# A change to a kernel

A Trainium2 kernel in Tile. Each change is traced through the code before it is run; then its result is given, and at the end why.

## The inputs

From the reference program:

~~~python
D_MODEL = 2048
BATCH = 1
SEQ = 256
DEPTH = 1
HEAD_DIM = 128
MIX_WIDTH = D_MODEL
FOURIER_WIDTH = MIX_WIDTH // 4
ATTN_WIDTH = MIX_WIDTH - FOURIER_WIDTH
N_Q_HEADS = ATTN_WIDTH // HEAD_DIM
GQA_GROUP = 3
N_KV_HEADS = N_Q_HEADS // GQA_GROUP
KV_WIDTH = N_KV_HEADS * HEAD_DIM
FOURIER_GROUP_DIM = 128
N_FOURIER_GROUPS = FOURIER_WIDTH // FOURIER_GROUP_DIM
IN_WIDTH = ATTN_WIDTH + 2 * KV_WIDTH + FOURIER_WIDTH
WINDOW = 128
BLOCK = 128
D_FF = ((8 * D_MODEL // 3 + 127) // 128) * 128
CONV_WIDTH = 3
EPS = 1e-6
NEG_INF = -1e30
kernel_name = "hybrid_window_gqa_fnet_convffn_block"
_drawn_inputs = setup_inputs
def setup_inputs(seed: int = 0) -> dict:
    key = jax.random.key(seed)
    ks = jax.random.split(key, 16)
    f32 = jnp.float32
    x = jax.random.normal(ks[0], (BATCH, SEQ, D_MODEL), f32)
    norm1_g = 1.0 + 0.02 * jax.random.normal(ks[1], (D_MODEL,), f32)
    w_in = jax.random.normal(ks[2], (D_MODEL, IN_WIDTH), f32) * D_MODEL ** -0.5
    sink = 0.5 * jax.random.normal(ks[3], (N_Q_HEADS,), f32)
    w_fourier = jax.random.normal(ks[4], (N_FOURIER_GROUPS, FOURIER_GROUP_DIM, FOURIER_GROUP_DIM), f32) * FOURIER_GROUP_DIM ** -0.5
    attn_out_g = 1.0 + 0.02 * jax.random.normal(ks[5], (ATTN_WIDTH,), f32)
    fourier_out_g = 1.0 + 0.02 * jax.random.normal(ks[6], (FOURIER_WIDTH,), f32)
    w_out = jax.random.normal(ks[7], (MIX_WIDTH, D_MODEL), f32) * MIX_WIDTH ** -0.5
    norm2_g = 1.0 + 0.02 * jax.random.normal(ks[8], (D_MODEL,), f32)
    w_up = jax.random.normal(ks[9], (D_MODEL, 2 * D_FF), f32) * D_MODEL ** -0.5
    dw_w = jax.random.normal(ks[10], (CONV_WIDTH, 1, D_FF), f32) * CONV_WIDTH ** -0.5
    dw_b = 0.02 * jax.random.normal(ks[11], (D_FF,), f32)
    w_down = jax.random.normal(ks[12], (D_FF, D_MODEL), f32) * D_FF ** -0.5
    normf_g = 1.0 + 0.02 * jax.random.normal(ks[13], (D_MODEL,), f32)
    return {"x": x, "norm1_g": norm1_g, "w_in": w_in, "sink": sink, "w_fourier": w_fourier,
            "attn_out_g": attn_out_g, "fourier_out_g": fourier_out_g, "w_out": w_out,
            "norm2_g": norm2_g, "w_up": w_up, "dw_w": dw_w, "dw_b": dw_b, "w_down": w_down,
            "normf_g": normf_g}
def setup_inputs(seed=0):
    import zlib
    import numpy as np
    out = dict(_drawn_inputs(seed))
    spreads = {}
    factors = {'attn_out_g': 4.24,
     'fourier_out_g': 7.13,
     'norm2_g': 4.707,
     'dw_b': 6.794,
     'normf_g': 2.775}
    for name, (base, spread) in spreads.items():
        noise = np.random.default_rng([zlib.crc32(name.encode()), seed]).standard_normal(out[name].shape)
        drawn = base * np.exp(spread * noise) if base else spread * noise
        out[name] = __import__('jax').numpy.asarray(drawn.astype(out[name].dtype))
    for name, factor in factors.items():
        out[name] = (out[name] * factor).astype(out[name].dtype)
    return out
~~~

## The kernel

This version passes the check below. Parts that the changes do not touch are left out, as marked.

~~~python
from contextlib import ExitStack
import concourse.bass as bass
import concourse.tile as tile
from concourse import mybir
from concourse._compat import with_exitstack
from concourse.masks import make_identity
F32 = mybir.dt.float32
F32R = mybir.dt.float32r
AF = mybir.ActivationFunctionType
ALU = mybir.AluOpType
P = 128
D = 2048
# ... lines 13 to 21 left out
DFF = 5504
NF = DFF // P
EPS = 1e-6
WINDOW = 128
FAR = 1e32
WARM = 7
U_HEAD, U_ROW = 16, 768
H = S // 2
N_POS = 3 * H
SHIFT = 16
PRODUCT_SHIFT = 28
V_G2, V_GA, V_GF, V_DW, V_DB, V_SINK = 0, 16, 28, 32, 161, 204
V_N = 216
class Joined:
    def __init__(self, a, b, n):
        self.parts, self.n = (a, b), n
    def __getitem__(self, key):
        s = key[1]
        if s.stop <= self.n:
            return self.parts[0][:, s]
        return self.parts[1][:, s.start - self.n : s.stop - self.n]
def slopes():
    def pow2(n):
        start = 2.0 ** (-8.0 / n)
        return [start ** (i + 1) for i in range(n)]
    return pow2(8) + pow2(16)[0::2][: NH - 8]
QK_ORDER = []
for _g in range(NKV):
    QK_ORDER += [("k", _g)] + [("q", _g * GQA + _i) for _i in range(GQA)]
FLIPS = range(NH - 1)
SOON = (NH - 3, NH - 2)
QK_FIRST = {n: (2, 2) if n in (8, 12) else (1, 0) for n in range(16)}
N_U, N_V, N_QK = 0, 4, 8
# ... lines 55 to 68 stand in the diff
            return (g, *divmod(j - first, n))
    return None
# ... lines 71 to 83 stand in the diff
    return items + [("last", c) for c in range(4)]
@with_exitstack
def block_kernel(
    ctx: ExitStack,
    tc: tile.TileContext,
    x: bass.AP,
    w_u_x: bass.AP,
    vecs: bass.AP,
    wf: bass.AP,
    w_in: bass.AP,
    w_out: bass.AP,
# ... lines 95 to 101 stand in the diff
    c_chan: bass.AP,
    c_rel: bass.AP,
    out: bass.AP,
):
    nc = tc.nc
    SL = slopes()
    ctx.enter_context(tc.manual_schedule())
    base = ctx.enter_context(tc.tile_pool(name="base", bufs=1))
    wp = ctx.enter_context(tc.tile_pool(name="wp", bufs=1))
    mm = ctx.enter_context(tc.tile_pool(name="mm", bufs=4, space=bass.MemoryType.PSUM))
    dn = ctx.enter_context(tc.tile_pool(name="dn", bufs=4, space=bass.MemoryType.PSUM))
    def f32(ap):
        return ap.bitcast(F32)
    def bank(pool, name):
        return pool.tile([P, 512], F32, tag=pool.name, name=name)
    units = [(w_u_x[i], 2048) for i in range(4)] + [(w_in[i], 2048) for i in range(20)]
    units += [(w_out[i], 2048) for i in range(16)]
    shifts = [(SHIFT, SHIFT)] * 8 + [(0, SHIFT)] * 16 + [(0, 0)] * 16
    n_front = len(units)
    items, up_index = ff_items(), {}
    for n, it in enumerate(items):
        if it[0] == "product":
            continue
        up_index[n] = len(units)
        if it[0] in ("gate", "val"):
# ... lines 127 to 136 stand in the diff
    def load(i):
        if i < len(units) and i not in raws:
            src, n = units[i]
            raws[i] = wp.tile([P, 2048], F32, tag="raw", name=f"raw{i}", bufs=RAW)
            nc.sync.dma_start(raws[i][:, 0:n], src)
    def parts_of(i):
        halves[i] = tuple(
            wp.tile([P, 2176], F32R, tag=h, name=f"{h}{i}", bufs=3)[:, s : s + 2048]
            for h, s in zip(("hi", "lo"), shifts[i])
        )
        return halves[i]
    def split_high(i, o=0, n=2048, tiles=parts_of):
        if i >= len(units):
            return
        if i not in halves:
            tiles(i)
        s = slice(o, min(o + n, units[i][1]))
        nc.scalar.activation(halves[i][0][:, s], raws[i][:, s], AF.Copy)
    def split_low(i, o=0, n=2048, reload=True):
        if i >= len(units):
            return
        hi, lo = halves[i]
        s = slice(o, min(o + n, units[i][1]))
        nc.vector.tensor_tensor(lo[:, s], raws[i][:, s], f32(hi[:, s]), ALU.subtract)
        if s.stop == units[i][1] and reload:
            load(i + RAW)
            load_more(i + RAW)
    def split(i):
        split_high(i)
# ... lines 166 to 225 left out
    ps = bank(dn, "ps_warm")
    for _ in range(WARM):
# ... lines 228 to 235 left out
    def rstd_of(ssq, width, name, n=2, r=None):
        var = base.tile([P, n], F32, tag="var" + name, name="var" + name)
        nc.vector.tensor_scalar(var, ssq, 1.0 / width, EPS, ALU.mult, ALU.add)
        if r is None:
# ... lines 240 to 242 left out
    def row_ssq(parts, t, c, b, name):
        junk = wp.tile([P, 512], F32, tag="junk", name=f"junk{name}{c}{b}")
        nc.scalar.activation(
            junk, t[:, b, :], AF.Square, accum_out=parts[:, b, c : c + 1]
        )
    rows = ctx.enter_context(tc.tile_pool(name="rows", bufs=1, space=bass.MemoryType.DRAM))
# ... lines 249 to 265 left out
        return d
    def blocks_in(d, t):
        nc.sync.dma_start(t, d.rearrange("(s f) i q r -> (f i) s (q r)", f=4))
    def moving_weights(hi, lo, n, kk, act, b, ps, first, last, q0=0):
        for q, k in enumerate(kk, q0):
            ah = act(k)[:, b * P : (b + 1) * P]
            al = act(k)[:, S + b * P : S + (b + 1) * P]
            wh, wl = hi[:, q * n : (q + 1) * n], lo[:, q * n : (q + 1) * n]
            nc.tensor.matmul(ps, ah, wh, start=first and q == q0, stop=False)
            nc.tensor.matmul(ps, al, wh, start=False, stop=False)
            nc.tensor.matmul(
                ps, ah, wl, start=False, stop=last and q == q0 + len(kk) - 1
            )
    def still_weights(hi, lo, ps, kk, first=(0, 0)):
        todo = [list(kk), list(kk)]
        order = [(i, todo[i].pop(0)) for i in range(2) for _ in range(first[i])]
        while todo[0] or todo[1]:
            order += [(i, todo[i].pop(0)) for i in range(2) if todo[i]]
        for n, (i, k) in enumerate(order):
            x = slice(0, S if i else 2 * S)
            nc.tensor.matmul(
                ps[:, x], (hi, lo)[i][:, k * P : (k + 1) * P], hk(k)[:, x],
                start=n == 0 and k == 0, stop=n == len(order) - 1 and k == NK - 1,
            )
    def hk(k):
        return hT[k // 4][:, k % 4, :]
    def step(i, ahead=2):
        if i + ahead == n_front + 1:
            split_high(i + ahead)
# ... lines 295 to 303 stand in the diff
        run(before, i)
        work(*halves.pop(i))
        run(beside, i)
        step(i)
        run(behind, i)
    for c in range(4):
        t = base.tile([P, 4, 512], F32R, tag=f"hT{c}", name=f"hT{c}")
        hT.append(t)
    ps_u = [bank(mm, f"ps_u{b}") for b in range(2)]
    for k in range(NK):
        c, q = k // 4, k % 4
        if q == 0:
            hi, lo = (t.rearrange("p (k c) -> p k c", k=4) for t in parts_of(c))
        n = 1 if c < 2 else 2
        if k in (0, 2):
            nc.vector.tensor_copy(hi[:, q, :], u_part(k, 0, FW)[:, 0, :])
        split_scaled(hk(k), u_part(k, FW, S)[:, 0, :], g1[:, k : k + 1])
        if q % n == 0:
            w, h = u_part(k, 0, FW, n), hi[:, q : q + n, :]
            if k not in (0, 2):
                nc.scalar.activation(h, w, AF.Copy)
            nc.vector.tensor_tensor(lo[:, q : q + n, :], w, f32(h), ALU.subtract)
        if k < 4:
            for p, w in enumerate([hi, hi, lo]):
                for b in range(2):
                    o = p % 2 * S + b * P
                    nc.tensor.matmul(
                        ps_u[b], hk(k)[:, o : o + P], w[:, q, :],
                        start=k == 0 and p == 0, stop=False,
                    )
        else:
            for b in range(2):
                moving_weights(
                    *halves[c], 512, [k], hk, b, ps_u[b], False, k == NK - 1, q0=q
                )
        if q == 3:
            del halves[c]
# ... lines 341 to 371 left out
    def row_parts(name):
        return [
            ph.tile([P, 2, FW], F32R, tag=f"{name}_{p}", name=f"{name}_{p}")
# ... lines 375 to 385 left out
    def fold_back():
        t = folded.pop("turned")
# ... lines 388 to 392 left out
    def fold():
        back = folded.pop("back")
# ... lines 395 to 399 left out
    def fold_low():
        for q in range(2):
            nc.vector.tensor_tensor(u_lo[:, q, :], folded.pop(q), f32(u_hi[:, q, :]), ALU.subtract)
# ... lines 403 to 408 left out
    def token_row_in():
        row_in(held.pop("row"), r1b)
# ... lines 411 to 417 left out
    at(behind, 4, token_row_out)
    at(behind, 5, query_scales)
    at(behind, 6, fold)
    at(beside, 7, fold_low)
    cat = {}
    def feature_out(ps, slot, g, sq, first):
        t = cat_pool.tile([P, 512], F32R, tag="cat", name=f"cat{slot}")
        one = sq
        if not first:
            one = wp.tile([P, 512], F32, tag="junk", name=f"sq{slot}")[:, 0:S]
        nc.scalar.activation(one, ps, AF.Square)
        split_scaled(t, ps, g)
        cat[slot] = t
        if not first:
# ... lines 432 to 436 left out
        w = ph.tile([P, S], F32, tag="add", name=f"sums_{part}", bufs=2)
# ... lines 438 to 454 left out
    held = {}
    def fourier_positions():
# ... lines 457 to 459 left out
        cos, last, od, sin = pos[:, 0:H], pos[:, H : H + 1], pos[:, 2 * H - odd : 2 * H], pos[:, 2 * H :]
        nc.scalar.activation(pos_s[:, H:], cos, AF.Copy)
        nc.scalar.activation(pos_s[:, H - 1 : H], last, AF.Copy)
# ... lines 463 to 467 left out
        for src, (hi, lo) in (
            (chan, (chan_parts[:, 0, :], chan_parts[:, 1, :])), (wfs, wfs_parts)
        ):
            nc.vector.tensor_copy(hi, src)
            nc.vector.tensor_tensor(lo, src, f32(hi), ALU.subtract)
    def fourier_weights():
        for part in range(2):
            ps = held["g", part] = bank(dn, f"ps_g{part}")
# ... lines 476 to 480 left out
    def fourier_weights_out():
        for part in range(2):
            nc.scalar.activation(Gs[part], held.pop(("g", part)), AF.Copy)
    us = {}
    def fourier_rows(g):
        ps = held["f", g] = bank(dn, f"ps_f{g}")
# ... lines 487 to 497 left out
    def fourier_rows_out(g):
        ps = held.pop(("f", g))
# ... lines 500 to 508 left out
    def fourier_channels(g):
        ps = held["y", g] = bank(dn, f"ps_y{g}")
# ... lines 511 to 515 left out
    def fourier_channels_copy(g):
        h, ps = ph.tile([P, S], F32, tag="tmp", name=f"yh{g}", bufs=2), held.pop(("y", g))
# ... lines 518 to 523 left out
    def fourier_channels_join(g):
        h = held.pop(("h", g))
# ... lines 526 to 531 left out
    def fourier_channels_out(g):
        feature_out(held.pop(("y", g)), NH + g, vcol(V_GF + g), sq_f, g == 0)
# ... lines 534 to 542 left out
    at(before, 6, fourier_weights)
    at(beside, 6, fourier_weights_out)
    at(beside, 8, lambda: rows_out(v_hi, v_lo, ps_v))
    for g in range(NG):
        at(before, 9, fourier_rows, g)
        at(beside, 9 + g // 2, fourier_rows_out, g)
    at(behind, 8, distances)
    def fourier_channels_steps():
        for g in range(NG):
            i = 10 + g
            at(before, i, fourier_channels, g)
            at(beside, i, fourier_channels_copy, g)
            at(behind, i, fourier_channels_join, g)
            at(beside, i + 1, fourier_channels_out, g)
        at(behind, N_OUT + 1, total_scale, sq_f, "f", FW)
    ps_v = [bank(mm, f"ps_v{b}") for b in range(2)]
    for c in range(4):
        def work(hi, lo):
            for b in range(2):
                moving_weights(
# ... lines 563 to 567 left out
    def qk_out(kind, h, ps):
        tmp = ph.tile([P, S], F32, tag="tmp", name=f"tmp_{kind}{h}", bufs=2)
        nc.scalar.activation(tmp, ps[:, S : 2 * S], AF.Copy)
        add = ph.tile([P, S], F32, tag="add", name=f"add_{kind}{h}", bufs=2)
        nc.vector.tensor_tensor(add, ps[:, 0:S], tmp, ALU.add)
        if kind == "k":
            nc.vector.tensor_tensor(add, add, r1b, ALU.mult)
        st["add", kind, h] = add
    def qk_parts(kind, h):
        add = st.pop(("add", kind, h))
        t = ph.tile([P, 512], F32R, tag=f"{kind}T", name=f"{kind}T{h}", bufs=2)
        if kind == "k":
# ... lines 580 to 583 left out
        qk_sb[kind, h] = t
    def scores(h):
        ps = st["s", h] = bank(dn, f"ps_s{h}")
        qT, kT = qk_sb.pop(("q", h)), qk_sb["k", h // GQA]
# ... lines 588 to 596 left out
    def scores_out(h):
        ps = st.pop(("s", h))
# ... lines 599 to 628 left out
    def turn(h):
        ps = st["t", h] = bank(dn, f"ps_t{h}")
        sc = st.pop(("sc", h))[0]
# ... lines 632 to 638 left out
    def turn_out(h):
        ps = st.pop(("t", h))
# ... lines 641 to 647 left out
    def flip_out(h):
        sc = st.pop(("sc", h))[0]
# ... lines 650 to 652 left out
    def flip_in(h):
        t = ph.tile([P, 512], F32, tag="sc", name=f"flop{h}", bufs=4)
        t = st["t", h] = t.rearrange("p (s c) -> p s c", s=2)
        blocks_in(st.pop(("d", h)), t)
    def flip_parts(h):
        t = st.pop(("t", h)).rearrange("p s (q b j) -> p s b q j", q=4, b=2)
# ... lines 659 to 662 left out
        hi, lo = (x.rearrange("p (s b q j) -> p s b q j", s=2, b=2, q=4) for x in pt)
# ... lines 664 to 667 left out
    def values(h):
        g = h // GQA
        pt = st.pop(("p", h))
        ps = st["o", h] = bank(dn, f"ps_o{h}")
# ... lines 672 to 680 left out
    def values_out(h):
        feature_out(st.pop(("o", h))[:, 0:S], h, vcol(V_GA + h), sq_a, h == 0)
# ... lines 683 to 685 left out
    for i in range(N_QK, N_OUT + 8):
        heads = {i - s: h for (kind, h), s in slot_of.items() if kind == "q"}
        new = [kh for kh, s in slot_of.items() if i - s == 1]
        for n, h in sorted(heads.items()):
            if n == values_at(h):
                at(before, i, values, h)
        if 4 in heads and heads[4] not in FLIPS:
            at(before, i, turn, heads[4])
        if 2 in heads:
            at(before, i, scores, heads[2])
        for kind, h in new:
            at(beside, i, lambda k=kind, h=h: qk_out(k, h, st.pop(("ps", k, h))))
        for n, h in sorted(heads.items()):
            if n == values_at(h) - 1 and h in FLIPS:
                at(beside, i, flip_parts, h)
        for kind, h in new:
            at(beside, i, qk_parts, kind, h)
        for n, h in sorted(heads.items()):
# ... lines 704 to 713 left out
        if 2 in heads:
            at(behind, i, exps, heads[2])
    fourier_channels_steps()
    for n, (kind, h) in enumerate(QK_ORDER):
        def work(hi, lo):
            ps = st["ps", kind, h] = bank(mm, f"ps_{kind}{h}")
# ... lines 720 to 723 left out
    added = set()
# ... lines 725 to 750 left out
    def flip_x_in(c):
        t = turned_tiles(c)[1]
        t = st["x", c] = t.rearrange("p (k c) -> p k c", k=4)
        blocks_in(st.pop(("d", "x")), t)
    def flip_x_parts(c):
        x = st.pop(("x", c)).rearrange("p k (q b j) -> p k b q j", q=4, b=2)
# ... lines 757 to 768 left out
        hT2.append(t)
    at(behind, N_OUT + 5, total_scale, sq_a, "a", AW)
    ps_a = {}
    for n, (c, kq) in enumerate(OUT_ORDER):
        i = N_OUT + n
        def work(hi, lo):
            if kq == 0:
                ps_a[c] = [bank(mm, f"ps_a{c}{b}") for b in range(2)]
            if kq == 3:
                ps_a[c, "f"] = [bank(dn, f"ps_ff{c}{b}") for b in range(2)]
            ps = ps_a[c] if kq < 3 else ps_a[c, "f"]
            for b in range(2):
                moving_weights(
                    hi, lo, 512, range(4 * kq, 4 * kq + 4), cat.get, b, ps[b],
# ... lines 783 to 785 left out
        if kq >= 2:
            part = "a" if kq == 2 else "f"
            ps = ps_a[c] if kq < 3 else ps_a[c, "f"]
            last = c in added
# ... lines 790 to 793 left out
            at(behind if (c, kq) == (0, 2) else beside, i + 1, out_add, c, part, ps)
            if last:
                at(behind, i + 1, out_sums, c)
                at(behind, i + 1, flip_x_out, c)
# ... lines 798 to 800 left out
    assert not (before or beside or behind), (before, beside, behind)
    fp = ctx.enter_context(tc.tile_pool(name="fp", bufs=2))
    hT[:] = hT2
    r2b = fp.tile([P, S], F32, tag="r2b", name="r2b", bufs=1)
    parts = {}
    gate_out, sums_of, act = {}, {}, {}
    def own_tiles(i):
        halves[i] = tuple(
            fp.tile([P, 2048], F32R, tag="rawd", name=f"{h}{i}") for h in ("hi", "lo")
        )
    def shifted_tiles(i):
        own_tiles(i)
        hi, lo = halves[i]
        end = fp.tile([P, S], F32R, tag="cv", name=f"lo_end{i}")
        n = (NK - 1) * P
        halves[i] = hi, Joined(lo[:, SHIFT : SHIFT + n], end[:, SHIFT : SHIFT + P], n)
    def scaled_sum(ps, name):
        tmp = fp.tile([P, S], F32, tag="ftmp", name=f"ft_{name}")
        nc.scalar.activation(tmp, ps[:, S : 2 * S], AF.Copy)
        add = fp.tile([P, S], F32, tag="fadd", name=f"fa_{name}", bufs=3)
        nc.vector.tensor_tensor(add, ps[:, 0:S], tmp, ALU.add)
        nc.vector.tensor_tensor(add, add, r2b, ALU.mult)
        sums_of[name] = add
    def gate_conv(j):
        ga = sums_of.pop(f"g{j}")
        w = [vcol(V_DW + 3 * j + i) for i in range(3)]
        cv = fp.tile([P, S], F32, tag="cv", name=f"cv{j}")
        nc.scalar.activation(cv, ga, AF.Identity, bias=vcol(V_DB + j), scale=w[1])
        nc.vector.scalar_tensor_tensor(
            cv[:, 1:S], ga[:, 0 : S - 1], w[0], cv[:, 1:S], ALU.mult, ALU.add
        )
        nc.vector.scalar_tensor_tensor(
            cv[:, 0 : S - 1], ga[:, 1:S], w[2], cv[:, 0 : S - 1], ALU.mult, ALU.add
        )
        gate_out[j] = cv
    def gate_gelu(j):
        cv = gate_out[j]
# ... lines 838 to 847 stand in the diff
            nc.vector.tensor_tensor(va, va, ge, ALU.mult)
            sums_of[j] = va
            act[j] = act["pair"][:, q % 2, :]
            return
        g, half, q = group_of(j)
# ... lines 853 to 860 stand in the diff
    PLACE.update({"N5": (1, 1), "P6": (0, 0), "P7": (0, 1), "N3": (1, 0)})
    def block_of(g, name):
# ... lines 863 to 868 stand in the diff
        nc.scalar.activation(o[:, 0], a, AF.Copy)
# ... lines 870 to 875 stand in the diff
            tt(a11, a10, a11, ALU.subtract)
            tt(a10, a00, a10, ALU.subtract)
        else:
            tt(a00, a11, a00, ALU.subtract)
            tt(a01, a00, a01, ALU.add)
    ring, ring_tiles = [(g, c, w) for g in range(len(GROUPS)) for c in range(2) for w in "abdc"], {}
    ring_next = [0]
    def weights_of(g, c, w):
        n = c * 4 + "abcd".index(w)
        return w_down_two[n] if g == 0 else w_down[8 * (g - 1) + n]
    def ring_tile(g, tag, name, bufs):
        t = fp.tile([P, 2048], F32, tag=tag, name=name, bufs=bufs)
        return t[:, 0 : 512 * GROUPS[g][1]]
    def ring_load():
        if ring_next[0] < len(ring):
            key = ring[ring_next[0]]
            ring_next[0] += 1
            ring_tiles[key] = ring_tile(key[0], "rawd", "rawd%d%d%s" % key, 2)
            nc.sync.dma_start(ring_tiles[key], weights_of(*key))
    pending = []
    def split_product(g, c, p):
        raw = {w: ring_tiles.get((g, c, w)) for w in "abcd"}
        x = ring_tiles["x"]
        src = {"P1": raw["a"], "N3": raw["d"], "P7": raw["b"], "P2": raw["c"]}.get(p, x)
        hi, lo = (
            wp.tile([P, 2176], F32R, tag=h, name=f"{h}_{p}_{g}{c}", bufs=3)[
                :, PRODUCT_SHIFT : PRODUCT_SHIFT + 512 * GROUPS[g][1]
            ]
            for h in ("hi", "lo")
        )
        halves["product", g, c, p] = (hi, lo)
        nc.scalar.activation(hi, src, AF.Copy)
        nc.vector.tensor_tensor(lo, src, f32(hi), ALU.subtract)
        if p in ("P1", "P7", "N3", "P2"):
            ring_load()
        elif p == "N5":
            nc.gpsimd.dma_start(x, weights_of(g, c, "d"), accum_op=ALU.add)
        elif p == "P6":
            nc.gpsimd.dma_start(x, weights_of(g, c, "c"), accum_op=ALU.add)
        elif p == "N4" and (g, c) != (len(GROUPS) - 1, 1):
            pending.append(lambda: first_sums(g + c, 1 - c))
# ... lines 917 to 921 left out
    def split_item(n):
        if n >= len(items):
            return
        it = items[n]
        if n in up_index:
            split(up_index[n])
            if pending:
                pending.pop(0)()
        else:
            while pending:
                pending.pop(0)()
            split_product(*it[1:])
    def ff_step(n):
        run(beside, n)
        split_item(n + 2)
        run(behind, n)
    def up_posts(n, kind, j, ps):
        if kind == "gate":
            at(beside, n + 1, scaled_sum, ps, f"g{j}")
            at(beside, n + 2, gate_conv, j)
            at(behind, n + 2, gate_gelu, j)
        else:
            at(beside, n + 1, scaled_sum, ps, f"v{j}")
            at(beside, n + 2, val_mult, j)
            if j + 1 in [first + 2 * n for first, n in GROUPS]:
                g = group_of(j)[0]
                at(behind, n + 1, operand, g, "P1")
                at(behind, n + 2, operand, g, "N4")
                at(behind, n + 3, operand_sums, g, 0)
                at(behind, n + 4, operand, g, "P7")
                at(behind, n + 4, operand, g, "P2")
                at(behind, n + 5, operand_sums, g, 1)
# ... lines 954 to 960 stand in the diff
        (c, p): fp.tile([P, 512], F32, tag=f"z_{p}{c}", name=f"z_{p}{c}", bufs=1)
        for c in range(2)
        for p in ("P6", "P7")
# ... lines 964 to 969 stand in the diff
                nc.scalar.activation(z, ps, AF.Copy)
            else:
                tt(z, ps, z, ALU.add)
        else:
            n, t = {"P2": (0, 0), "N3": (1, 0), "N4": (0, 1)}[p]
# ... lines 975 to 980 stand in the diff
        if step == 0:
            tt(u, p1, u, ALU.add)
            tt(x00, p1, x00, ALU.add)
            w = st["w", c] = wp.tile([P, 512], F32, tag="junk", name=f"sum01_{c}")
            tt(w, n5, u, ALU.subtract)
        elif step == 1:
            tt(u, u, p7, ALU.add)
            tt(x01, x01, st["w", c], ALU.add)
            tt(x10, x10, u, ALU.add)
        else:
            w = st.pop(("w", c))
            tt(w, w, p7, ALU.subtract)
            tt(x11, x11, w, ALU.add)
    def by_parts(ps, o, hi, lo, n, first, last):
        for p in range(n):
            s = slice(p * 512, (p + 1) * 512)
            nc.tensor.matmul(ps, o[:, 0, p, :], hi[:, s], start=first and p == 0, stop=False)
            nc.tensor.matmul(ps, o[:, 1, p, :], hi[:, s], start=False, stop=False)
            nc.tensor.matmul(ps, o[:, 0, p, :], lo[:, s], start=False, stop=last and p == n - 1)
    def down_out(c, pss):
        for b in range(2):
            xb = xs[c][:, b, :]
            nc.vector.tensor_tensor(xb, pss[b], xb, ALU.add)
    ssq3 = base.tile([P, 2, 32], F32, tag="ssq3", name="ssq3")
    def first_squares(b):
        nc.vector.tensor_scalar(ssq3[:, b, 3:4], ssq3[:, b, 0:1], EPS, None, ALU.add)
    ready = {(c, b): xs[c][:, b, :] for c in range(4) for b in range(2)}
    def by_factors(c, b, y=None, engine=nc.vector):
# ... lines 1009 to 1015 stand in the diff
            k = c if c < 3 else 4
            junk = wp.tile([P, 512], F32, tag="junk", name=f"junkc{c}{b}")
            nc.scalar.activation(
                junk[:, 0:n], xb, AF.Square, scale=D**-0.5, accum_out=ssq3[:, b, k : k + 1]
            )
    def add_squares(b, o, n, v0, k):
        x, v = xs[3][:, b, o : o + n], ssq3[:, b, k : k + 1]
        nc.vector.tensor_tensor_reduce(Z[0, "P6"][:, 0:n], x, x, 1.0 / D, v0, ALU.mult, ALU.add, v)
        return v
    def other_squares(b, v):
        nc.vector.tensor_scalar(
            v, v, ssq3[:, b, 1:2], ssq3[:, b, 2:3], ALU.add, ALU.add
        )
        return v
    def last_scale(b, v):
        r = base.tile([P, 1], F32, tag=f"rstd3{b}", name=f"rstd3{b}")
        nc.gpsimd.tensor_tensor(r, v, half_pow[:, 0:1], ALU.pow)
        return r
    def scaled(c, b, r, o=0, n=512, engine="vector", queue=nc.sync):
        y = ready[c, b][:, o : o + n]
        k = c * 512 + o
        if c == 3:
            gf = gfb[:, k : k + n]
            nc.vector.scalar_tensor_tensor(y, y, r, gf, ALU.mult, ALU.mult)
        elif engine == "vector":
            nc.vector.tensor_scalar(y, y, r, None, ALU.mult)
        else:
            nc.scalar.activation(y, y, AF.Copy, scale=r)
        queue.dma_start(out[b * P : (b + 1) * P, k : k + n], y)
    def last_out_post(c, part, ps):
        i = n_front + 2
        out_add(c, part, ps)
        flip_x_out(c)
        for o, n in ((0, 512), (512, 1536)):
            split_low(i - 1, o, n)
        out_sums(c)
        split_high(i)
        split_low(i, 0, 1024)
        tot2 = base.tile([P, 2], F32, tag="tot2", name="tot2")
        nc.vector.tensor_reduce(tot2, ssq2, mybir.AxisListType.X, ALU.add)
        rstd_of(tot2, D, "2", r=r2b[:, 0:2])
        split_low(i, 1024, 1024, reload=False)
        row = row_out(r2b, "2")
        flip_x_in(c)
# ... lines 1060 to 1066 stand in the diff
        ps = bank(mm, f"ps_{kind}{j}")
        opening.append((ps, *halves.pop(n_front + q)))
        still_weights(*opening[q][1:], ps, range(12))
        if q == 0:
            last_out_post(*last_out)
        if q == 1:
            i = up_index[3]
            split_high(i, tiles=shifted_tiles)
            for o, n in ((0, 2048 - P), (2048 - P, P)):
                split_low(i, o, n)
    flip_x_parts(3)
    hT[:] = hT2
    for q, (ps, hi, lo) in enumerate(opening):
        still_weights(hi, lo, ps, range(12, NK))
        if q == 0:
            scaled_sum(ps, "g0")
            for o in (0, 1024):
                split_high(up_index[OPEN], o, 1024)
                split_low(up_index[OPEN], o, 1024)
    split_item(OPEN + 1)
    at(beside, 4, scaled_sum, opening[1][0], "v0")
    at(beside, 4, gate_conv, 0)
    at(behind, 4, gate_gelu, 0)
    at(beside, 5, scaled_sum, opening[2][0], "g1")
    at(beside, 5, val_mult, 0)
    at(beside, 5, gate_conv, 1)
    at(behind, 5, gate_gelu, 1)
    at(beside, 5, scaled_sum, opening[3][0], "v1")
    at(beside, 6, val_mult, 1)
    for n, it in enumerate(items):
        if n < OPEN:
            continue
        if it[0] == "last":
            break
        if n in (4, 5):
            ring_load()
        if n == 6:
            pending.append(lambda: first_sums(0, 0))
        if it[0] in ("gate", "val"):
            kind, j = it
            ps = bank(mm, f"ps_{kind}{j}")
            still_weights(*halves.pop(up_index[n]), ps, range(NK))
            ff_step(n)
            up_posts(n, kind, j, ps)
            continue
# ... lines 1112 to 1122 stand in the diff
                at(beside, n + 1, product_out, g, c, p, ps)
# ... lines 1124 to 1144 stand in the diff
        for q, k in enumerate(LAST):
            w = slice(q * 512 + o, q * 512 + o + n)
            ah, al = (act[k][:, p * S + b * P : p * S + (b + 1) * P] for p in range(2))
            end = q == len(LAST) - 1
            nc.tensor.matmul(ps, ah, hi[:, w], start=q == 0, stop=False)
            nc.tensor.matmul(ps, al, hi[:, w], start=False, stop=False)
            nc.tensor.matmul(ps, ah, lo[:, w], start=False, stop=end)
        if (c, b) == (0, 0):
# ... lines 1153 to 1158 stand in the diff
    split_low(i + 2)
    last_product(0, 0)
    first_squares(0)
    by_factors(0, 0, engine=nc.gpsimd)
    for c in (1, 2):
        last_product(c, 0)
        by_factors(c, 0, engine=nc.gpsimd)
    last_product(3, 0)
    v = add_squares(0, 0, 512, ssq3[:, 0, 3:4], 4)
    r3 = last_scale(0, other_squares(0, v))
    last_product(0, 1)
    scaled(3, 0, r3)
    for c in range(3):
        scaled(c, 0, r3, engine="scalar")
    first_squares(1)
    last_product(1, 1)
    by_factors(0, 1)
    by_factors(1, 1, Z[1, "P6"])
    last_product(2, 1)
    by_factors(2, 1, Z[1, "P7"])
    last_product(3, 1, 0, 256)
    v, most = base.tile([P, 1], F32, tag="most31", name="most31"), ssq3[:, 1, 3:4]
    for k in (1, 2, 4):
        nc.gpsimd.tensor_tensor(v, most, ssq3[:, 1, k : k + 1], ALU.add)
        most = v
    last_product(3, 1, 256, 256)
    r3 = last_scale(1, add_squares(1, 256, 256, v, 0))
    scaled(2, 1, r3, 0, 256)
    scaled(0, 1, r3, engine="scalar")
# ... lines 1188 to 1193 stand in the diff
    x = f(inp["x"]).reshape(2, P, D)
    def tiles(v):
        return f(v).reshape(-1, P).T
    def moving(w, cols):
        return f(w[:, cols]).reshape(-1, 4, P, cols.stop - cols.start).transpose(
            0, 2, 1, 3
        ).reshape(-1, P, 4 * (cols.stop - cols.start))
    def still(w, c0):
        return f(w[:, c0 : c0 + P]).reshape(-1, P, P).transpose(1, 0, 2).reshape(1, P, -1)
    w_in = np.asarray(inp["w_in"])
    u_cols = slice(AW + 2 * NKV * HD, AW + 2 * NKV * HD + FW)
    by_k = [f(w_in[:, u_cols]).reshape(NK, P, FW), x.reshape(S, NK, P).transpose(1, 2, 0)]
    u_x = np.concatenate(by_k, axis=2).reshape(4, 4, P, U_ROW).transpose(0, 2, 1, 3)
    g1 = np.broadcast_to(tiles(inp["norm1_g"]), (4, P, U_HEAD))
    u_x = np.concatenate([g1, u_x.reshape(4, P, -1)], axis=2)
    start = {"q": 0, "k": AW}
    kv = NKV * HD
    win = np.concatenate(
        [moving(w_in, slice(AW + kv, AW + 2 * kv))]
        + [still(w_in, start[t] + h * HD) for t, h in QK_ORDER]
    )
    w_out = np.asarray(inp["w_out"])
    wout = np.concatenate(
        [moving(w_out, slice(c * 512, (c + 1) * 512))[k : k + 1] for c, k in OUT_ORDER]
    )
    w_up = np.asarray(inp["w_up"])
    wup = np.concatenate(
        [still(w_up, o + j * P) for j in range(NF) for o in (0, DFF)]
    )
    w_dn = np.asarray(inp["w_down"])
    def rows_by(tiles, cols):
        w = f(w_dn[tiles[0] * P : (tiles[-1] + 1) * P, cols : cols + 512])
        return w.reshape(len(tiles), P, 512).transpose(1, 0, 2).reshape(P, -1)
    downs = [
        rows_by(range(k, k + m), c + n)
        for first, m in GROUPS
        for c in (0, 512)
# ... lines 1231 to 1237 stand in the diff
        [tiles(inp["norm2_g"]), tiles(inp["attn_out_g"]),
         tiles(inp["fourier_out_g"]), dw, tiles(inp["dw_b"]), sink], axis=1,
    )
    t = np.arange(S)
    ang = 2.0 * np.pi * ((t[:, None] * t[None, :]) % S) / S
    near, k = ang[:H], np.r_[np.arange(0, H, 2), np.arange(1, H, 2), H]
    even = (k % 2 == 0) * 1.0
    c_pos = np.zeros((P, N_POS))
    c_pos[:, 0 : H + 1] = np.cos(near[:, k])
    c_pos[0, 0 : H + 1] = even
    c_pos[0, 2 * H - H // 2 : 2 * H] = 1.0
    c_pos[1:, 2 * H + 1 :] = np.sin(near[1:, 1:H])
    k = np.arange(P)
    ang = 2.0 * np.pi * ((k[:, None] * k[None, :]) % P) / P
    c_chan = np.concatenate([np.cos(ang), -np.sin(ang)], axis=1) / np.sqrt(S * P)
    dist = np.abs(t[:, None] - t[None, :]).astype(np.float64)
    c_rel = np.where(dist <= WINDOW, dist, FAR).reshape(2, P, S).transpose(1, 0, 2)
    return {
        "x": np.ascontiguousarray(x.transpose(1, 0, 2)),
        "w_u_x": np.ascontiguousarray(u_x),
        "vecs": np.ascontiguousarray(vecs),
        "wf": np.ascontiguousarray(f(inp["w_fourier"]).transpose(1, 0, 2).reshape(P, FW)),
        "w_in": win,
        "w_out": wout,
# ... lines 1262 to 1268 stand in the diff
        "c_chan": np.ascontiguousarray(c_chan, dtype=np.float32),
        "c_rel": np.ascontiguousarray(c_rel.reshape(P, 2 * S), dtype=np.float32),
    }
def kernel(**inputs):
    import concourse.bacc as bacc
    from concourse.bass_utils import run_bass_kernel_spmd
    nc = bacc.Bacc("TRN2", target_bir_lowering=False, num_devices=1)
    arrays, args = {}, []
    for name, a in _layout(inputs).items():
        arrays[f"in_{name}"] = a
        args.append(nc.dram_tensor(f"in_{name}", a.shape, F32, kind="ExternalInput").ap())
    args.append(nc.dram_tensor("out_y", (S, D), F32, kind="ExternalOutput").ap())
    with tile.TileContext(nc) as tc:
        block_kernel(tc, *args)
    r = run_bass_kernel_spmd(nc, [arrays], core_ids=[0])
    return r.results[0]["out_y"].reshape(1, S, D)
~~~

## The check

Each version is built for the chip and then run in the instruction-level simulator with its race detector on. The run must end, and the outputs must be finite and agree with the reference within bounds. A version can fail by a data race, a semaphore race, a deadlock, NaN or inf, wrong values, a read of memory that it has not written, or a refusal by the build. The simulator fills memory that was never written with NaN and refuses most reads of bytes that still belong to an earlier tile. Tile gives a tile its slot at its first write; tiles of one tag take their slots in the order in which the code first writes them, while other ready work may be reordered; a deadlock over slots is found when the kernel is built.

## Change 1, to the kernel above

~~~diff
--- before.py
+++ after.py
@@ -55,14 +55,16 @@
 N_OUT = N_QK + len(QK_ORDER)
 OUT_ORDER = [(0, 0), (1, 0), (0, 1), (1, 1), (0, 3), (0, 2), (1, 3), (1, 2)]
 OUT_ORDER += [(c, k) for c in (2, 3) for k in range(4)]
-GROUPS = [(0, 2), (4, 4), (12, 4), (20, 4), (28, 4)]
-LATE = list(range(36, 40))
+GROUPS = [(0, 4), (8, 4), (16, 4), (24, 4), (32, 4)]
 LAST = list(range(40, NF))
+GFB_AT = (len(GROUPS) - 1, 1, "N4")
 PRODUCTS = [
     ["P1", "P7", "N5", "N3", "P6", "P2", "N4"], ["P1", "N5", "P7", "N3", "P6", "P2", "N4"]
 ]
+LAST_PRODUCTS = PRODUCTS
+MOVES = {}
 PATTERNS = ["uuu" + "su" * 13 + "s"] * (len(GROUPS) - 1)
-PATTERNS += ["uuu" + "su" * 6 + "sdu" + "ssu" * 2 + "suuss" + "ddd"]
+PATTERNS += ["uuu" + "su" * 3 + "s" * 11]
 def group_of(j):
     for g, (first, n) in enumerate(GROUPS):
         if j < first + 2 * n:
@@ -71,13 +73,12 @@
 def ff_items():
     def ups(first, end):
         return [(kind, j) for j in range(first, end) for kind in ("gate", "val")]
-    firsts = [first for first, _ in GROUPS] + [LATE[0], NF]
+    firsts = [first for first, _ in GROUPS] + [LAST[0], NF]
     items = ups(0, firsts[1])
     for g, pattern in enumerate(PATTERNS):
         todo = {
             "u": ups(firsts[g + 1], firsts[g + 2]),
-            "s": [("product", g, c, p) for c in range(2) for p in PRODUCTS[c]],
-            "d": [("down", c) for c in range(4)],
+            "s": [("product", g, c, p) for c in range(2) for p in (LAST_PRODUCTS if g == len(GROUPS) - 1 else PRODUCTS)[c]],
         }
         items += [todo[c].pop(0) for c in pattern]
         assert not (todo["u"] or todo["s"]), (g, todo)
@@ -95,7 +96,6 @@
     w_up: bass.AP,
     w_down_two: bass.AP,
     w_down: bass.AP,
-    w_down_late: bass.AP,
     w_down_last: bass.AP,
     normf_g: bass.AP,
     c_pos: bass.AP,
@@ -127,10 +127,7 @@
             units.append((w_up[2 * it[1] + (it[0] == "val")], 2048))
             shifts.append((0, SHIFT))
             continue
-        elif it[0] == "down":
-            units.append((w_down_late[it[1]], 2048))
-        else:
-            units.append((w_down_last[it[1]], 512 * len(LAST)))
+        units.append((w_down_last[it[1]], 512 * len(LAST)))
         shifts.append((0, 0))
     RAW = 3
     raws, halves = {}, {}
@@ -295,9 +292,19 @@
         else:
             split(i + ahead)
     before, beside, behind = {}, {}, {}
+    done = set()
     def at(when, i, f, *a):
+        if MOVES and (when is beside or when is behind) and i > 0:
+            key = (f.__name__, *(x for x in a if isinstance(x, (int, str))))
+            if key in MOVES:
+                s = 2 * i + (when is behind) + MOVES[key]
+                when, i = (beside, behind)[s % 2], s // 2
+                assert s >= at.slot, (key, s, at.slot)
         when.setdefault(i, []).append((f, a))
+    at.slot = 0
     def run(when, i):
+        if when is not before:
+            at.slot = 2 * i + (when is behind) + 1
         for f, a in when.pop(i, []):
             f(*a)
     def unit(i, work):
@@ -838,10 +845,10 @@
         nc.scalar.activation(cv, cv, AF.Gelu)
     def val_mult(j):
         va, ge = sums_of.pop(f"v{j}"), gate_out.pop(j)
-        if j >= LATE[0]:
-            q = j - LATE[0]
+        if j >= LAST[0]:
+            q = j - LAST[0]
             if q % 2 == 0:
-                tag = ("va", "va", "op_P1", "op_N5")[q // 2]
+                tag = "va"
                 act["pair"] = fp.tile(
                     [P, 2, 512], F32R, tag=tag, name=f"act_{j}", bufs=3 if tag == "va" else 1
                 )
@@ -853,8 +860,13 @@
         if q == 0:
             parts[g, half] = fp.tile([P, 4, S], F32, tag="va", name=f"va{g}k{half}", bufs=3)
         nc.vector.tensor_tensor(parts[g, half][:, q, :], va, ge, ALU.mult)
+        done.add(("val", j))
+        first, m = GROUPS[g]
+        if all(("val", k) in done for k in range(first + half * m, first + half * m + m)):
+            done.add(("half", g, half))
     def act_parts(j):
         t, va = act[j], sums_of.pop(j)
+        done.add(("act", j))
         nc.scalar.activation(t[:, 0:S], va, AF.Copy)
         nc.vector.tensor_tensor(t[:, S : 2 * S], va, f32(t[:, 0:S]), ALU.subtract)
     PLACE = {"P1": (0, 0), "P2": (1, 0), "N4": (1, 1)}
@@ -863,6 +875,12 @@
         k, t = PLACE[name]
         return parts[g, k][:, 0 : GROUPS[g][1], t * P : (t + 1) * P]
     def operand(g, name):
+        need = {"P1": 0, "N4": 1, "P7": (0,), "P2": 1, "N5": (0,), "N3": (1,), "P6": (1,)}[name]
+        if isinstance(need, tuple):
+            assert ("sums", g, need[0]) in done
+        else:
+            assert ("half", g, need) in done
+        done.add(("op", g, name))
         o = fp.tile([P, 2, 4, P], F32R, tag=f"op_{name}", name=f"op_{name}", bufs=1)
         o = o[:, :, 0 : GROUPS[g][1], :]
         a = block_of(g, name)
@@ -870,6 +888,11 @@
         nc.vector.tensor_tensor(o[:, 1], a, f32(o[:, 0]), ALU.subtract)
         parts[name] = o
     def operand_sums(g, half):
+        if half == 0:
+            assert {("op", g, "P1"), ("op", g, "N4")} <= done
+        else:
+            assert ("sums", g, 0) in done and ("op", g, "P2") in done
+        done.add(("sums", g, half))
         a00, a10, a01, a11 = (block_of(g, n) for n in ("P1", "P7", "P2", "N4"))
         tt = nc.vector.tensor_tensor
         if half == 0:
@@ -954,7 +977,7 @@
                 at(behind, n + 5, operand, g, "N5")
                 at(behind, n + 6, operand, g, "N3")
                 at(behind, n + 7, operand, g, "P6")
-            if j >= LATE[0]:
+            if j >= LAST[0]:
                 at(behind, n + 2, act_parts, j)
     held = {(c, p): bank(dn, f"ps_{p}_{c}") for c in range(2) for p in ("P1", "N5")}
     Z = {
@@ -964,6 +987,7 @@
     }
     def product_out(g, c, p, ps):
         tt = nc.vector.tensor_tensor
+        done.add(("out", g, c, p))
         if p in ("P6", "P7"):
             z = Z[c, p]
             if g == 0:
@@ -975,6 +999,10 @@
             xb = xs[2 * n + c][:, t, :]
             tt(xb, ps, xb, ALU.add)
     def shared_out(c, step):
+        g = len(GROUPS) - 1
+        assert {("out", g, c, "P6"), ("out", g, c, "P7"), ("mm", c, "P1"), ("mm", c, "N5")} <= done
+        assert step == 0 or ("shared", c, step - 1) in done
+        done.add(("shared", c, step))
         p1, n5, u, p7 = held[c, "P1"], held[c, "N5"], Z[c, "P6"], Z[c, "P7"]
         x00, x10, x01, x11 = (xs[2 * n + c][:, t, :] for n in range(2) for t in range(2))
         tt = nc.vector.tensor_tensor
@@ -1009,7 +1037,11 @@
         x = ready[c, b]
         y = ready[c, b] = x if y is None else y
         engine.tensor_tensor(y, x, gfb[:, c * 512 : (c + 1) * 512], ALU.mult)
+    def fused(c, p):
+        return False
     def last_post(c, b, ps, o=0, n=512):
+        assert ("shared", c % 2, b + c // 2) in done
+        assert all(("out", len(GROUPS) - 1, c % 2, p) in done for p in ("P2", "N3", "N4") if not fused(c % 2, p))
         xb = xs[c][:, b, o : o + n]
         nc.vector.tensor_tensor(xb, ps, xb, ALU.add)
         if o + n < 512 or c < 3:
@@ -1060,7 +1092,7 @@
         row_in(row, r2b)
         load(i + RAW)
     OPEN = 4
-    opening, joined = [], {}
+    opening = []
     nc.gpsimd.memset(r2b[:, 0:32], 1.0)
     for q in range(OPEN):
         kind, j = items[q]
@@ -1112,11 +1144,11 @@
         if it[0] == "product":
             kind, g, c, p = it
             end = g == len(GROUPS) - 1
+            assert ("op", g, p) in done
+            if end:
+                done.add(("mm", c, p))
             if (c, p) in held:
                 by_parts(held[c, p], parts[p], *halves.pop(it), GROUPS[g][1], g == 0, end)
-            elif end and p in ("P2", "N4"):
-                ps = joined[c, p] = bank(mm, f"ps_{p}{g}{c}")
-                by_parts(ps, parts[p], *halves.pop(it), GROUPS[g][1], True, False)
             else:
                 ps = bank(mm, f"ps_{p}{g}{c}")
                 by_parts(ps, parts[p], *halves.pop(it), GROUPS[g][1], True, True)
@@ -1124,21 +1156,12 @@
             if end and p == ("N4", "P6")[c]:
                 for q in range(3):
                     at(behind, n + 1 + (1 + c) * q, shared_out, c, q)
-        else:
-            kind, c = it
-            hi, lo = halves.pop(up_index[n])
-            if c < 2:
-                ps = [joined.pop((c, p)) for p in ("P2", "N4")]
-            else:
-                ps = [bank(mm, f"ps_l{c}{b}") for b in range(2)]
-            for b in range(2):
-                moving_weights(hi, lo, 512, LATE, act.get, b, ps[b], c >= 2, True)
-            at(beside, n + 1, down_out, c, ps)
-            if c == 1:
+            if (g, c, p) == GFB_AT:
                 gfb = fp.tile([P, D], F32, tag="sumw", name="gfb", bufs=1)
                 nc.gpsimd.dma_start(gfb, normf_g.partition_broadcast(P))
         ff_step(n)
     i = up_index[n]
+    assert all(("act", k) in done for k in LAST[:-1])
     def last_product(c, b, o=0, n=512):
         hi, lo = halves[i + c]
         ps = bank(dn, f"ps_e{c}{b}{o}")[:, 0:n]
@@ -1153,6 +1176,10 @@
             n0 = items.index(("last", 0))
             run(beside, n0)
             split(i + 3)
+            run(behind, n0)
+        elif b == 0:
+            n0 = items.index(("last", c))
+            run(beside, n0)
             run(behind, n0)
         last_post(c, b, ps, o, n)
     split_high(i + 2, tiles=own_tiles)
@@ -1188,6 +1215,7 @@
     scaled(2, 1, r3, 256, 256)
     scaled(1, 1, r3, engine="scalar", queue=nc.scalar)
     scaled(3, 1, r3)
+    assert not (before or beside or behind), (before, beside, behind)
 def _layout(inp):
     import numpy as np
     f = lambda a: np.ascontiguousarray(np.asarray(a), dtype=np.float32)
@@ -1231,7 +1259,6 @@
         for k in (first, first + m)
         for n in (0, 1024)
     ]
-    late = [rows_by(LATE, 512 * c) for c in range(4)]
     dw = f(inp["dw_w"]).reshape(3, NF, P).transpose(2, 1, 0).reshape(P, 3 * NF)
     sink = np.broadcast_to(f(inp["sink"])[None, :], (P, NH))
     vecs = np.concatenate(
@@ -1262,7 +1289,6 @@
         "w_up": wup,
         "w_down_two": np.stack(downs[:8]),
         "w_down": np.stack(downs[8:]),
-        "w_down_late": np.stack(late),
         "w_down_last": np.stack([rows_by(LAST, 512 * c) for c in range(4)]),
         "normf_g": f(inp["normf_g"]),
         "c_pos": np.ascontiguousarray(c_pos, dtype=np.float32),
~~~

### Trace

1. The diff, hunk by hunk.
   - `GROUPS` becomes five groups of 4 (tiles 0 to 39), `LATE` goes, and `LAST` stays 40 to 42. `GFB_AT`, `LAST_PRODUCTS` and an empty `MOVES` appear, and the last pattern changes.
   - `ff_items` and the unit list lose "down". The `w_down_late` argument and its array go.
   - `at`/`run` gain `done`, `MOVES` and `at.slot`.
   - `val_mult` and `act_parts` put act pairs only in tag `va`. `operand`, `operand_sums`, `product_out`, `shared_out` and `last_post` gain asserts.
   - `joined` goes, so P2 and N4 of the last group close their own banks. `gfb` (tag `sumw`) moves to item (4,1,N4).
   - `last_product` runs posts at later items when b is 0, and a final assert requires empty post tables.

2. Item numbers. `ups(0, 8)` gives items 0..15. Each of four patterns has 3+26+1 = 30 letters, with 16 u and 14 s, so they cover 16..135. The last has 3+6+11 = 20 letters: u = 6 (tiles 40..42) and s = 14. It covers 136..155, and the "last" items are 156..159. The count assert in `ff_items` holds.

3. Are operands ready at their products? In group 0, val 7 is n=15: P1 is made behind 16, N4 17, sums 18, P7/P2 19, sums and N5 20, N3 21, P6 22. Products are P1 19, P7 21, N5 23. Middle group 1 has val 15 at n=44: P1 behind 45, N4 46, P7 48, against products at 49 and 51. Old N4 is read at item 45, before its single slot is rewritten behind 46. Last group has val 39 at n=134: P1 135, N4 136, P7 138, N5 139, N3 140, P6 141, against products 139, 141, 143, 145, 146. Every `assert ("op", g, p) in done` holds.

4. Tag `va`, 3 slots. va4k0 and va4k1 are live until behind 141. act_40 is first written by `act_parts(40)` behind 139 and takes the third slot, whose group 3 tile was last read long before. act_42 is first written behind 146, after `operand(4,"P6")` at 141 has read va4k0. There is no cycle, and 4096 bytes is the size of both shapes.

5. Weights. `rows_by` now yields 2048 columns for each of 40 blocks. `w_down_two` holds 8 and `w_down` holds 32, and `weights_of` indexes 8*(g-1)+n up to 31. The argument order matches the dict order after the removal. The ring takes a,b,d,c per (g,c), and splits free them in the order a,b,d,c in both product lists. The body of `first_sums` is left out. Its call before item 149 comes from `while pending`, after P2's split loaded the next b.

6. Does `gfb` overwrite live sums? If x occupies `sumw`, its last printed reader is the split of N4 (item 155), issued in `ff_step(153)`. `gfb` is written at item 155, and the final N4 queues no further `first_sums`. Tracked accesses give the order.

7. PSUM. Held banks start at g==0 and stop at g==4, one accumulation per bank. P2/N4 now use `True, True` and are evacuated at the next item's `beside`, so four `mm` slots suffice. The `dn` banks of `held` are last read by `shared_out` step 0: behind 149 for c=0, behind 154 for c=1. `ps_e00` can therefore obtain a bank.

8. `shared_out` times. For c=0, N4 is item 148, so steps run behind 149, 150, 151. For c=1, P6 is item 153, so `n + 1 + (1 + c) * q` gives 154, 156, 158. Step 0 needs P6 out (beside 154) and P7 out (beside 152): met. Step 1 runs inside `last_product(0, 0)`. Step 2 runs inside `last_product(2, 0)` by the new `elif b == 0`.
   The `last_post` asserts need step b + c//2: (1,0) needs 0, (3,0) and (1,1) need 1, and (3,1) needs 2. N4's output for c=1 lands at beside 156. All hold, and the last assert finds the tables empty.

9. What stays alive between steps 0 and 2? `w = st["w", c] = wp.tile([P, 512], F32, tag="junk", ...)` is written at step 0 and last read at step 2 by `tt(x11, x11, w)`. The pool is `tile_pool(name="wp", bufs=1)` and this call names no `bufs`, so `junk` has one slot. For c=1 the slot is occupied from behind 154 to behind 158. In the old pattern's tail "suuss"+"ddd", P6 is the s before "uuss", so the steps lay at +1, +3, +5, with +5 the first of "ddd", before any last product. Now they do not.

10. Who else takes `junk` in that window? `last_post(0, 0)` has c < 3, so it makes `junk = wp.tile([P, 512], F32, tag="junk", ...)` and writes it with `nc.scalar.activation(junk..., accum_out=ssq3[:, b, k : k + 1])`. That first write needs the slot of `sum01_1`. The slot is released only after the two VectorE instructions of step 2, traced two products later. `last_post(1, 0)` asks for the slot as well.

11. Can step 2 overtake? `first_squares(0)` comes right after `last_product(0, 0)`. It is a VectorE `tensor_scalar` reading `ssq3[:, 0, 0:1]`, the very accumulator output of that blocked activation. In code order VectorE meets it before step 2. The Trainium skill's PSUM page states that the ScalarE and VectorE queues are strict FIFO. The chain is then: the activation waits for the slot, the slot waits for step 2, step 2 stands behind `first_squares(0)`, and that waits for the activation. The cycle is closed while code order is kept, as `tc.manual_schedule()` suggests.
   Data alone does not force it: step 2 reads `w`, Z[1,"P7"] and xs[3], none produced by the blocked work. A builder that hoists ready VectorE work could escape.

12. Remaining places. Z[1,"P6"] and Z[1,"P7"] are reused by `by_factors(1, 1, ...)` and `by_factors(2, 1, ...)`, after step 2 in the code. `add_squares` overwrites Z[0,"P6"], finished behind 151. Raw units load three ahead, and the last split at item 156 loads i+3. `rawd` is empty of ring tiles before `own_tiles` at i+2. The algebra covers tiles 0..39 in groups plus 40..42, so values hold.

13. Weighing. Operand order, act pairs, weights and banks all close. The fault is the one-slot `junk` tag, held by `sum01_1` across `last_post(0, 0)` and `last_post(1, 0)`. It is certain if the manual order is kept and avoidable only by hoisting step 2. The forecast is a slot deadlock found at build.

Verdict before the run: it deadlocks (chance of passing: 27 in 100).

### Result

The version deadlocked.

~~~text
DeadlockException: Deadlock detected!
Tile junkc00_8221 (needed by I-8222, InstActivation from kernel.py::1050) is waiting for a slot of tag 'junk' of pool 'wp' (bufs=1); all of that tag's slots are held by sum01_1_8176.
Tile ps_e110_8292 (needed by I-8293, InstMatmult from kernel.py::1172) is waiting for a slot of tag 'dn' of pool 'dn' (bufs=4); all of that tag's slots are held by ps_e010_8270, ps_e100_8225, ps_e200_8239, ps_e300_8255.
If the tiles on a line above must be live at the same time, raise bufs= for their tag or give some of them another tag.
  line 1307, in kernel: with tile.TileContext(nc) as tc:
~~~

## Trying a fix

Steps 9 to 11 found it: `sum01_1` holds the one `junk` slot that `junkc00` needs. The second line follows: `ps_e110` waits for banks whose releases queue behind that stall. Consecutive steps, at 154, 155 and 156, finish before `last_post(0, 0)` without another slot.

~~~diff
--- before.py
+++ after.py
@@ -1156,5 +1156,5 @@
             if end and p == ("N4", "P6")[c]:
                 for q in range(3):
-                    at(behind, n + 1 + (1 + c) * q, shared_out, c, q)
+                    at(behind, n + 1 + q, shared_out, c, q)
             if (g, c, p) == GFB_AT:
                 gfb = fp.tile([P, D], F32, tag="sumw", name="gfb", bufs=1)
~~~

For c=1 step 2 now runs from `run(behind, n0)` at item 156, before `last_post(0, 0)` writes `junk`, so the slot is free in code order. P6 and P7 are already out at 154, and the c=0 steps stay at 149 to 151. No tile, bank or byte is added, and the asserts still hold. A second slot cycle hidden by the first, or one resting on left-out code, is the remaining risk. Chance of passing: 88 in 100.

The patched version passed the check.

The pass confirms that ending step 2 before `last_post(0, 0)` removes the cycle, and it showed no second fault; the patched version was not run on a chip. It cures the fault and keeps the whole change. What it gives up is the two-item spacing of the c=1 steps, which stood in the first kernel too. No other printed place needed the same repair. That `first_squares(0)` alone blocks VectorE is not proven.

## Why change 1 failed

A one-slot tile kept across deferred steps must see its last reader before the next first write of its tag, unless that reader can run past what waits on that write. Here the message's holder and the code decide; the message does not name the VectorE instruction that blocks step 2, so that link is likely. Before the change, step 2 fell on a closing `down` item, ahead of the last products.

On a chip. The build stops while the instructions are being ordered, so no program exists and nothing reaches a chip.

The trace in hindsight. The forecast was right. Steps 9 to 11 decided it, and the result settles step 11's doubt about hoisting: step 2 did not escape. The patched version, which moves only the c=1 steps 1 and 2, agrees.

Step 4 is false in "va4k0 and va4k1 are live until behind 141": `N3` is the last reader of va4k1, behind 140. Step 12 is false in "finished behind 151" of Z[0,"P6"]: step 1 uses it last, behind 150, since of the `Z` tiles step 2 reads only `p7`. Step 12 is also false in "the last split at item 156 loads i+3": `split(i + 3)` splits that unit, loaded earlier. Step 1 is false in listing `product_out` among the functions that gain asserts: it gains only `done.add(("out", g, c, p))`. None touches the verdict. Step 5's `first_sums` rested on a left-out body, and step 11's hoisting was a guess.

To carry over. When a change moves or removes the items that spaced deferred steps, recompute where each step now runs, and check for each one-slot tile held between steps whether another first write of that tag comes before the release in code order, and whether the releasing instruction stands behind that write, or behind anything that waits on it.
